# A change to a kernel

A Trainium2 kernel in Tile. Each change is traced through the code before it is run; then its result is given, and at the end why.

## The inputs

From the reference program:

~~~python
D_MODEL = 1024
BATCH = 1
SEQ = 1024
DEPTH = 2
D_MIX = D_MODEL
DN_HEADS = 4
DN_HEAD_DIM = 128
DN_WIDTH = DN_HEADS * DN_HEAD_DIM
DN_CONV = 4
CHUNK = 64
SC_WIDTH = D_MIX - DN_WIDTH
SC_GROUPS = 4
SC_GROUP_DIM = SC_WIDTH // SC_GROUPS
SC_CONV = 3
D_FF = ((8 * D_MODEL + 3 * 256 - 1) // (3 * 256)) * 256
W_IN_COLS = 4 * DN_WIDTH + 2 * DN_HEADS + 3 * SC_WIDTH
EPS = 1e-6
kernel_name = 'hybrid_gdn_shortconv_swiglu'
_drawn_inputs = setup_inputs
def setup_inputs(seed: int = 0) -> dict:
    key = jax.random.key(seed)
    ks = jax.random.split(key, 16)
    f32 = jnp.float32
    def nrm(k, shape, scale):
        return jax.random.normal(k, shape, f32) * scale
    def gain(k, shape):
        return 1.0 + 0.02 * jax.random.normal(k, shape, f32)
    x = nrm(ks[0], (BATCH, SEQ, D_MODEL), 1.0)
    norm1_g = gain(ks[1], (DEPTH, D_MODEL))
    w_in = nrm(ks[2], (DEPTH, D_MODEL, W_IN_COLS), D_MODEL ** -0.5)
    dn_conv_w = nrm(ks[3], (DEPTH, DN_CONV, 3 * DN_WIDTH), DN_CONV ** -0.5)
    dn_a_log = jnp.log(jax.random.uniform(ks[4], (DEPTH, DN_HEADS), f32, 1.0, 16.0))
    dt = jnp.exp(jax.random.uniform(ks[5], (DEPTH, DN_HEADS), f32, math.log(1e-3), math.log(1e-1)))
    dn_dt_bias = dt + jnp.log(-jnp.expm1(-dt))
    dn_norm_g = gain(ks[6], (DEPTH, DN_HEAD_DIM))
    sc_conv_w = nrm(ks[7], (DEPTH, SC_CONV, SC_WIDTH), SC_CONV ** -0.5)
    sc_norm_g = gain(ks[8], (DEPTH, SC_WIDTH))
    w_out = nrm(ks[9], (DEPTH, D_MIX, D_MODEL), D_MIX ** -0.5)
    norm2_g = gain(ks[10], (DEPTH, D_MODEL))
    ffn_w_gate = nrm(ks[11], (DEPTH, D_MODEL, D_FF), D_MODEL ** -0.5)
    ffn_w_up = nrm(ks[12], (DEPTH, D_MODEL, D_FF), D_MODEL ** -0.5)
    ffn_w_down = nrm(ks[13], (DEPTH, D_FF, D_MODEL), D_FF ** -0.5)
    final_norm_g = gain(ks[14], (D_MODEL,))
    return {'x': x, 'norm1_g': norm1_g, 'w_in': w_in, 'dn_conv_w': dn_conv_w,
            'dn_a_log': dn_a_log, 'dn_dt_bias': dn_dt_bias, 'dn_norm_g': dn_norm_g,
            'sc_conv_w': sc_conv_w, 'sc_norm_g': sc_norm_g, 'w_out': w_out,
            'norm2_g': norm2_g, 'ffn_w_gate': ffn_w_gate, 'ffn_w_up': ffn_w_up,
            'ffn_w_down': ffn_w_down, 'final_norm_g': final_norm_g}
def setup_inputs(seed=0):
    import zlib
    import numpy as np
    out = dict(_drawn_inputs(seed))
    spreads = {}
    factors = {'dn_norm_g': 5.197, 'sc_norm_g': 3.296, 'norm2_g': 3.07, 'final_norm_g': 2.871}
    for name, (base, spread) in spreads.items():
        noise = np.random.default_rng([zlib.crc32(name.encode()), seed]).standard_normal(out[name].shape)
        drawn = base * np.exp(spread * noise) if base else spread * noise
        out[name] = __import__('jax').numpy.asarray(drawn.astype(out[name].dtype))
    for name, factor in factors.items():
        out[name] = (out[name] * factor).astype(out[name].dtype)
    return out
~~~

## The kernel

This version passes the check below. Parts that the changes do not touch are left out, as marked.

~~~python
from contextlib import ExitStack
import concourse.bass as bass
import concourse.tile as tile
from concourse import mybir
from concourse.masks import make_identity
from concourse._compat import with_exitstack
F32 = mybir.dt.float32
F32R = mybir.dt.float32r
I32 = mybir.dt.int32
AF = mybir.ActivationFunctionType
ALU = mybir.AluOpType
AX = mybir.AxisListType
PSUM = bass.MemoryType.PSUM
DRAM = bass.MemoryType.DRAM
P = 128
T = 1024
D = 1024
KD = D // P
HALF = 512
NH = 4
NC = T // P
DFF = 2816
NF = DFF // P
EPS = 1e-6
BLK = 2
BASE = 32
NHB = 20
def dram_ap(t, offset, dims):
    a = t[:]
    return bass.AP(a.tensor, a.offset + offset, dims)
@with_exitstack
def tile_hybrid(ctx, tc, x, norm1_g, w_in, dn_conv_w, dn_a_log, dn_dt_bias, dn_norm_g,
                sc_conv_w, sc_norm_g, w_out, norm2_g, ffn_w_gate, ffn_w_up, ffn_w_down,
                final_norm_g, out):
    nc = tc.nc
    V, S, G, PE = nc.vector, nc.scalar, nc.gpsimd, nc.tensor
    dma = nc.sync.dma_start
    DEPTH = norm1_g.shape[0]
    const = ctx.enter_context(tc.tile_pool(name="const", bufs=1))
    ring = ctx.enter_context(tc.tile_pool(name="ring", bufs=4))
    hpool = ctx.enter_context(tc.tile_pool(name="hpool", bufs=NHB))
    sm = ctx.enter_context(tc.tile_pool(name="sm", bufs=2))
    wp = ctx.enter_context(tc.tile_pool(name="wp", bufs=1))
    pp = ctx.enter_context(tc.tile_pool(name="pp", bufs=1, space=PSUM))
    SB = {"y": 2, "th": 2, "pre": 2, "rb": 1, "x1": 2, "z": 4, "k": 5, "v": 1, "q": 5, "row": 1, "eta": 1,
          "sqp": 1, "kdec": 4, "v2": 4, "U": 4, "A": 4, "ub": 1, "yb": 1, "tb": 1, "Y": 4, "X": 1, "N": 1, "R": 1,
          "rr0": 1, "rr1": 1, "vn0": 1, "vn1": 1, "St": 6, "sqo": 1}
    PS = {"mm": 2, "fx": 1, "aux": 1, "ch0": 1, "ch1": 1, "o0": 1, "o1": 1}
    def sb(tag, name, shape=(P, HALF), dt=F32):
        return wp.tile(list(shape), dt, tag=tag, bufs=SB[tag], name=name)
    def ps_(tag, name, shape=(P, HALF)):
        return pp.tile(list(shape), F32, tag=tag, bufs=PS[tag], name=name)
    dram = ctx.enter_context(tc.tile_pool(name="dram", bufs=1, space=DRAM))
    ident = const.tile([P, P], F32, name="ident")
    make_identity(nc, ident)
    ones1 = const.tile([P, 1], F32, name="ones1")
    G.memset(ones1, 1.0)
    tri = const.tile([P, P], F32, name="tri")
    G.memset(tri, 1.0)
    G.affine_select(out=tri, in_=tri, compare_op=ALU.is_ge, fill=0.0, base=0,
                    pattern=[[1, P]], channel_multiplier=-1)
    nmask = {}
    for b in (32, 64):
        m = const.tile([P, P], F32, name=f"nmask{b}")
        G.memset(m, 0.0)
        for r in range(0, P, 2 * b):
            G.memset(m[r:r + b, r + b:r + 2 * b], -1.0)
        nmask[b] = m
    n_st1 = DEPTH * (8 + 8 + 48)
    n_st2 = DEPTH * (1 + 12 + 4)
    cst1 = const.tile([P, n_st1], F32, name="cst1")
    cst2 = const.tile([P, n_st2], F32, name="cst2")
    alog = const.tile([P, DEPTH, NH], F32, name="alog")
    dtb = const.tile([P, DEPTH, NH], F32, name="dtb")
    def c_norm1(l, k):
        return cst1[:, l * 8 + k:l * 8 + k + 1]
    def c_norm2(l, k):
        o = DEPTH * 8 + l * 8 + k
        return cst1[:, o:o + 1]
    def c_conv(l, j, c):
        o = DEPTH * 16 + l * 48 + j * 12 + c
        return cst1[:, o:o + 1]
    def c_og(l, k):
        o = l if k < 4 else DEPTH * 13 + l * 4 + (k - 4)
        return cst2[:, o:o + 1]
    def c_sconv(l, j, g):
        o = DEPTH + l * 12 + j * 4 + g
        return cst2[:, o:o + 1]
    xd = dram.tile([P, KD, T], F32, name="xd")
    od = [[dram.tile([P, HALF], F32, name=f"od{k}_{h}") for h in range(2)] for k in range(KD)]
    gd = [dram.tile([16, P], F32, name=f"gd{h}") for h in range(2)]
    USZ = 129 * 128
    ud = [dram.tile([4 * 129, 128], F32, name=f"ud{i}") for i in range(NH)]
    yd = [dram.tile([4 * 129, 128], F32, name=f"yd{i}") for i in range(NH)]
    wd = [dram.tile([4 * 129, 128], F32, name=f"wd{i}") for i in range(NH)]
    rd = [dram.tile([4, P], F32, name=f"rd{i}") for i in range(4)]
    NB = P // BASE
    def full_ap(t):
        return dram_ap(t, 0, [[128, 128], [USZ, 4], [1, 128]])
    def diag_ap(t):
        return dram_ap(t, 0, [[USZ // NB, 4 * NB], [128, BASE], [1, BASE]])
    def rsqrt(xin, shape, name, stream):
        y = sm.tile(shape, F32, tag=f"rs_y_{stream}", bufs=2, name=f"y_{name}")
        t = sm.tile(shape, F32, tag=f"rs_t_{stream}", bufs=1, name=f"t_{name}")
        h = sm.tile(shape, F32, tag=f"rs_h_{stream}", bufs=1, name=f"h_{name}")
        V.tensor_scalar(t.bitcast(I32), xin.bitcast(I32), 1, None, ALU.logical_shift_right)
        V.tensor_scalar(y.bitcast(I32), t.bitcast(I32), -1, 0x5F3759DF, ALU.mult, ALU.add)
        V.tensor_scalar(h, xin, -0.5, None, ALU.mult)
        for _ in range(3):
            V.tensor_tensor(t, y, y, ALU.mult)
            V.tensor_tensor(t, t, h, ALU.mult)
            V.scalar_tensor_tensor(y, t, 1.5, y, ALU.add, ALU.mult)
        return y
    def split_w(view, name, kd=KD, w=P):
        raw = ring.tile([P, kd, w], F32, tag="raw", bufs=3, name=f"raw_{name}")
        dma(raw, view)
        hi = ring.tile([P, kd, w], F32R, tag="whi", name=f"hi_{name}")
        lo = ring.tile([P, kd, w], F32R, tag="wlo", name=f"lo_{name}")
        S.copy(hi, raw)
        V.tensor_tensor(lo, raw, hi.bitcast(F32), ALU.subtract)
        return hi, lo
    def mm3(ps, w, m, n):
        for k in range(n):
            PE.matmul(ps, lhsT=w(k)[0], rhs=m(k)[0], start=k == 0, stop=False)
            PE.matmul(ps, lhsT=w(k)[0], rhs=m(k)[1], start=False, stop=False)
            PE.matmul(ps, lhsT=w(k)[1], rhs=m(k)[0], start=False, stop=k == n - 1)
    def hpair(name, k, half, ffn=False):
        if ffn and half == 1 and k == 2:
            t = sb("ub", f"hh_{name}_{k}", (P, 2, HALF), F32R)
            return t[:, 0, :], t[:, 1, :]
        if ffn and half == 1 and k > 2:
            return [sb(tag, f"h{p}_{name}_{k}", (P, HALF), F32R) for p, tag in (("hi", "k"), ("lo", "q"))]
        return [hpool.tile([P, HALF], F32R, tag="h", name=f"h{p}_{name}_{k}") for p in ("hi", "lo")]
    def row_r(ssq, name, stream="n"):
        m = sm.tile([P, 4], F32, tag="rr", bufs=2, name=f"rr_{name}")
        V.tensor_scalar(m, ssq, 1.0 / D, EPS, ALU.mult, ALU.add)
        y = sm.tile([P, 4], F32, tag="rowr", bufs=4, name=f"rowr_{name}")
        V.tensor_copy(y, rsqrt(m, [P, 4], name, stream))
        return y
    def make_h(xs, half, r, gain, tmp, bc, name, ffn=False):
        for c in range(4):
            PE.matmul(bc[:, c * P:(c + 1) * P], lhsT=r[:, c:c + 1].broadcast_to([P, P]), rhs=ident,
                      start=True, stop=True)
        res = []
        for k in range(KD):
            hi, lo = hpair(name, k, half, ffn)
            xk = xs(k)
            t = tmp(f"ht_{name}_{k}") if tmp else xk
            V.scalar_tensor_tensor(t, xk, gain(k), bc, ALU.mult, ALU.mult)
            S.copy(hi, t)
            (G if k % 2 else V).tensor_tensor(lo, t, hi.bitcast(F32), ALU.subtract)
            res.append((hi, lo))
        return res
    def wsl(w):
        return lambda k: (w[0][:, k, :], w[1][:, k, :])
    XT0 = ["U"] * 4 + ["row", "eta", "v", "sqp"]
    XT1 = ["Y"] * 4 + ["X", "N", "R", "sqo"]
    pre_w = {}
    def w_in_tile(l, c0, name, w=P):
        key = (l, name)
        if key not in pre_w:
            pre_w[key] = split_w(w_in[l][:, c0:c0 + w].rearrange("(k p) c -> p k c", p=P), name, w=w)
        return pre_w.pop(key)
    def w_in_early(l):
        for c0, name, w in ((2048, f"ba{l}_0", 8), (512, f"k{l}_0_0", P), (1024, f"v{l}_0_0", P)):
            pre_w[l, name] = split_w(w_in[l][:, c0:c0 + w].rearrange("(k p) c -> p k c", p=P), name, w=w)
    st1 = sb("rr0", "st1", (n_st1, P))
    st2 = sb("rr1", "st2", (n_st2, P))
    xts = []
    for c in range(4):
        xt = ring.tile([P, D], F32, tag="raw", bufs=3, name=f"xt_{c}") if c < 3 else sb("ub", f"xt_{c}", (P, D))
        dma(xt, x[0, c * P:(c + 1) * P, :])
        xts.append(xt)
    dma(st1[0:DEPTH * 8, :], norm1_g.rearrange("l (k p) -> (l k) p", p=P))
    dma(st1[DEPTH * 8:DEPTH * 16, :], norm2_g.rearrange("l (k p) -> (l k) p", p=P))
    dma(st1[DEPTH * 16:, :], dn_conv_w.rearrange("l j (c p) -> (l j c) p", p=P))
    dma(st2[0:DEPTH, :], dn_norm_g)
    dma(st2[DEPTH:DEPTH * 13, :], sc_conv_w.rearrange("l j (c p) -> (l j c) p", p=P))
    dma(st2[DEPTH * 13:, :], sc_norm_g.rearrange("l (c p) -> (l c) p", p=P))
    dma(alog, bass.AP(dn_a_log.tensor, dn_a_log.offset, [[0, P], [NH, DEPTH], [1, NH]]))
    dma(dtb, bass.AP(dn_dt_bias.tensor, dn_dt_bias.offset, [[0, P], [NH, DEPTH], [1, NH]]))
    xT0 = [sb(XT0[k], f"xT0_{k}") for k in range(KD)]
    ss = sm.tile([P, 4], F32, tag="ss0", name="ss0")
    for c, xt in enumerate(xts):
        sq = sb("yb", f"sq0_{c}", (P, D))
        S.activation(sq, xt, AF.Square, accum_out=ss[:, c:c + 1])
        for kk in range(2):
            ps = ps_(("ch0", "ch1", "o0", "o1")[(c * 2 + kk) % 4], f"xtp_{c}_{kk}", (P, 4, P))
            for k in range(4):
                PE.transpose(ps[:, k, :], xt[:, (kk * 4 + k) * P:(kk * 4 + k + 1) * P], ident)
            for k in range(4):
                (V.tensor_copy if k < 2 else S.copy)(xT0[kk * 4 + k][:, c * P:(c + 1) * P], ps[:, k, :])
    for st, cst, n in ((st1, cst1, n_st1), (st2, cst2, n_st2)):
        ps = ps_("aux", "cps")
        PE.transpose(ps[:, :n], st, ident[:n, :n])
        V.tensor_copy(cst, ps[:, :n])
    r = row_r(ss, "n1_0_0")
# ... lines 198 to 203 left out
    zero = sb("kdec", "zero", (P, 4, P))
    G.memset(zero, 0.0)
    for t in yd + wd:
        dma(full_ap(t), zero)
    rx1 = None
    for l in range(DEPTH):
        if True:
            w_l = w_in[l]
            hs = [h0, None]
            def tmp(tag, name, shape=(P, HALF)):
                return sb(tag, name, shape)
            def aux(name, shape=(P, HALF)):
                return ps_("aux", name, shape)
            def fx(name, shape=(P, HALF)):
                return ps_("fx", name, shape)
            def wcols(c0, n=P):
                return w_l[:, c0:c0 + n].rearrange("(k p) c -> p k c", p=P)
            beta = sm.tile([P, NC, NH], F32, tag="beta", name=f"beta{l}", bufs=1)
            gcum = sm.tile([P, NC, NH], F32, tag="gcum", name=f"gcum{l}", bufs=1)
            neta = sm.tile([P, NC, NH], F32, tag="neta", name=f"neta{l}", bufs=1)
            def ba(half):
                nm = f"{l}_{half}"
                wba = w_in_tile(l, 2048, f"ba{nm}", 8)
                ps = ps_("mm", f"ba_ps{nm}", (8, HALF))
                mm3(ps, wsl(wba), lambda k: hs[half][k], KD)
                rows = tmp("th", f"ba_rows{nm}", (8, HALF))
                S.copy(rows, ps)
                tp = fx(f"ba_tp{nm}", (P, 4, 8))
                for c in range(4):
                    PE.transpose(tp[:, c, :], rows[:, c * P:(c + 1) * P], ident[:8, :8])
                sh = [P, 4, NH]
                def st(tag):
                    return sm.tile(sh, F32, tag=f"ba_{tag}", bufs=1, name=f"{tag}{nm}")
                hsl4 = slice(half * 4, half * 4 + 4)
                e = st("e")
                V.tensor_scalar(e, tp[:, :, 0:NH], -87.0, None, ALU.max)
                S.activation(e, e, AF.Exp, scale=-1.0)
                V.tensor_scalar(e, e, 1.0, None, ALU.add)
                V.reciprocal(beta[:, hsl4, :], e)
                y, w, s, s2, p_ = st("y"), st("w"), st("s"), st("s2"), st("p")
                V.tensor_tensor(y, tp[:, :, NH:], dtb[:, l:l + 1, :].broadcast_to(sh), ALU.add)
                S.activation(w, y, AF.Abs)
                S.activation(w, w, AF.Exp, scale=-1.0)
                V.tensor_scalar(s, w, 2.0, None, ALU.add)
                V.reciprocal(s, s)
                V.tensor_tensor(s, s, w, ALU.mult)
                V.tensor_tensor(s2, s, s, ALU.mult)
                V.tensor_scalar(p_, s2, 2.0 / 17, 2.0 / 15, ALU.mult, ALU.add)
                for n in (13, 11, 9, 7, 5, 3, 1):
                    V.tensor_tensor(p_, p_, s2, ALU.mult)
                    V.tensor_scalar(p_, p_, 2.0 / n, None, ALU.add)
                V.tensor_tensor(p_, p_, s, ALU.mult)
                V.scalar_tensor_tensor(y, y, 0.0, p_, ALU.max, ALU.add)
                V.scalar_tensor_tensor(y, y, -1.0, alog[:, l:l + 1, :].broadcast_to(sh), ALU.mult, ALU.mult)
                gps = fx(f"gps{nm}")
                PE.matmul(gps[:, :16], lhsT=tri, rhs=y.rearrange("p c h -> p (c h)"), start=True, stop=True)
                V.tensor_copy(gcum[:, hsl4, :], gps[:, :16].rearrange("p (c h) -> p c h", h=NH))
                gtp = fx(f"gtp{nm}", (16, HALF))
                PE.transpose(gtp[:, :P], gcum[:, hsl4, :].rearrange("p c h -> p (c h)"), ident)
                grow = sm.tile([16, P], F32, tag="grow", bufs=1, name=f"grow{nm}")
                V.tensor_copy(grow, gtp[:, :P])
                dma(gd[half][:], grow)
                S.activation(neta[:, hsl4, :], gcum[:, hsl4, :], AF.Exp)
                V.tensor_scalar(neta[:, hsl4, :], neta[:, hsl4, :], -1.0, None, ALU.mult)
            def proj(w, half, name):
                ps = ps_("mm", f"ps_{name}")
                mm3(ps, wsl(w), lambda k: hs[half][k], KD)
                return ps
            halos = {}
            def halo_of(key):
                if key not in halos:
                    halos[key] = sm.tile([P, 3], F32, tag=f"halo{key}", bufs=1, name=f"halo{key}_{l}")
                return halos[key]
            def conv_silu(ps, chan, half, dst, name):
                halo = halo_of(f"c{chan}")
                pre = sb("pre", f"pre_{name}", (P, 3 + HALF))
# ... lines 280 to 293 left out
            def proj_kvq(hd, half):
                res = {}
                for ty, c0, ch in (("k", 512, 4), ("v", 1024, 8), ("q", 0, 0)):
                    nm = f"{ty}{l}_{hd}_{half}"
                    w = w_in_tile(l, c0 + hd * P, nm)
                    res[ty] = sb(ty, f"{ty}T_{nm}")
                    conv_silu(proj(w, half, nm), ch + hd, half, res[ty], nm)
                return res
            sh4 = [P, 4, P]
            def sumsq(ps, dst, nm, tag="sqp"):
                sq = tmp(tag, f"sq{nm}", sh4)
                S.activation(sq, ps, AF.Square)
                V.reduce_sum(dst, sq, axis=AX.X)
            def transposed(src, nm, bank=None):
                t = (bank or aux)(nm, sh4)
                for c in range(4):
                    PE.transpose(t[:, c, :], src[:, c * P:(c + 1) * P], ident)
                return t
            def prep(hd, half, pr):
                nm = f"{l}_{hd}_{half}"
                h4 = slice(half * 4, half * 4 + 4)
                def s4(tag):
                    return sm.tile([P, 4], F32, tag=f"d_{tag}", bufs=2, name=f"{tag}_{nm}")
                def s4k(tag):
                    return sm.tile([P, 4], F32, tag=f"d_{tag}", bufs=5, name=f"{tag}_{nm}")
# ... lines 319 to 329 left out
                for c in range(4):
                    S.activation(row[:, c, :], row[:, c, :], AF.Exp, bias=ngl[:, c:c + 1])
                sk, irk = s4("sk"), s4("irk")
                ktok = transposed(pr["k"], f"ktok_{nm}")
                kdec = sb("kdec", f"kdec_{nm}", sh4)
                S.copy(kdec, ktok)
                sumsq(kdec, sk, f"k_{nm}")
                V.tensor_scalar(sk, sk, 4 * EPS, None, ALU.add)
                rk = rsqrt(sk, [P, 4], f"rk{nm}", "k")
                V.tensor_tensor(irk, sk, rk, ALU.mult)
                c1, c2, kd = s4k("c1"), s4("c2"), s4("kd")
                V.tensor_tensor(kd, kdx, rk, ALU.mult)
                V.tensor_tensor(c1, beta[:, h4, hd], rk, ALU.mult)
                V.tensor_tensor(c2, c1, rk, ALU.mult)
                V.tensor_tensor(kdec, kdec, kd.unsqueeze(2).broadcast_to(sh4), ALU.mult)
                vtok = transposed(pr["v"], f"vtok_{nm}")
                v2 = sb("v2", f"v2_{nm}", sh4)
                V.scalar_tensor_tensor(v2, vtok, 0.5, irk.unsqueeze(2).broadcast_to(sh4), ALU.mult, ALU.mult)
                sq_, s_, s2_ = s4("sq"), s4k("s"), s4k("s2")
                qtok = transposed(pr["q"], f"qtok_{nm}")
                sumsq(qtok, sq_, f"q_{nm}")
                V.tensor_scalar(sq_, sq_, 4 * EPS, None, ALU.add)
                rq = rsqrt(sq_, [P, 4], f"rq{nm}", "q")
                V.tensor_scalar(s_, rq, 128.0 ** -0.5, None, ALU.mult)
                V.tensor_tensor(s2_, s_, s_, ALU.mult)
                U = sb("U", f"U_{nm}", sh4)
                A = sb("A", f"A_{nm}", sh4)
                for src, dst, sc in (("k", U, c2), ("q", A, rk)):
                    gp = aux(f"g{src}_{nm}", sh4)
                    for c in range(4):
                        cs = slice(c * P, (c + 1) * P)
                        PE.matmul(gp[:, c, :], lhsT=pr["k"][:, cs], rhs=pr[src][:, cs], start=True, stop=True)
                    for c in range(4):
                        V.scalar_tensor_tensor(dst[:, c, :], gp[:, c, :], sc[:, c:c + 1], row[:, c, :],
                                               ALU.mult, ALU.mult)
                G.tensor_tensor(pr["q"], pr["q"], eta.rearrange("p c i -> p (c i)"), ALU.mult)
                dma(full_ap(ud[hd]), U)
                pr.update(U=U, A=A, kdec=kdec, v2=v2, c1=c1, gl=gl, s=s_, s2=s2_)
            def invert(half, prs):
                B = BASE
                np_ = NH * 4 * NB
                ub = sb("ub", f"ub_{l}_{half}", (np_, B, B))
                yb = sb("yb", f"yb_{l}_{half}", (np_, B, B))
                tb = sb("tb", f"tb_{l}_{half}", (np_, B * B // 4))
                for hd in range(NH):
                    dma(ub[hd * 4 * NB:(hd + 1) * 4 * NB], diag_ap(ud[hd]))
                G.memset(yb, 0.0)
                G.affine_select(out=yb, in_=yb, compare_op=ALU.not_equal, fill=1.0, base=0,
                                pattern=[[1, B], [-1, B]], channel_multiplier=0)
                for j in range(B - 1):
                    r_, n = j + 1, B - 1 - j
                    t = tb[:, :r_ * n].rearrange("p (r n) -> p r n", n=n)
                    V.tensor_tensor(t, yb[:, :r_, j:j + 1].broadcast_to([np_, r_, n]),
                                    ub[:, j:j + 1, j + 1:].broadcast_to([np_, r_, n]), ALU.mult)
                    V.tensor_tensor(yb[:, :r_, j + 1:], yb[:, :r_, j + 1:], t, ALU.subtract)
                V.tensor_copy(ub, yb.rearrange("p r c -> p c r"))
                for hd in range(NH):
                    sl = slice(hd * 4 * NB, (hd + 1) * 4 * NB)
                    dma(diag_ap(wd[hd]), ub[sl])
                    dma(diag_ap(yd[hd]), yb[sl])
                for hd in range(NH):
                    nm = f"{l}_{hd}_{half}"
                    U = prs[hd]["U"]
                    Y = sb("Y", f"Y_{nm}", sh4)
                    X = sb("X", f"X_{nm}", sh4)
                    dma(X, full_ap(wd[hd]))
                    dma(Y, full_ap(yd[hd]))
                    for b in (32, 64):
                        N = sb("N", f"N{b}_{nm}", sh4)
                        G.tensor_tensor(N, U, nmask[b].unsqueeze(1).broadcast_to(sh4), ALU.mult)
                        rp = aux(f"rp{b}_{nm}", sh4)
                        for c in range(4):
                            PE.matmul(rp[:, c, :], lhsT=N[:, c, :], rhs=X[:, c, :], start=True, stop=True)
                        R = sb("R", f"R{b}_{nm}", sh4)
                        S.copy(R, rp)
                        def blk(t, o):
                            return t.rearrange("p c (m e i) -> p c m e i", e=2, i=b)[:, :, :, o, :]
                        if b < 64:
                            xp = aux(f"xp{b}_{nm}", sh4)
                            for c in range(4):
                                PE.matmul(xp[:, c, :], lhsT=Y[:, c, :], rhs=R[:, c, :], start=True, stop=True)
                            V.tensor_tensor(blk(X, 0), blk(xp, 0), blk(X, 0), ALU.add)
                        yp = aux(f"yp{b}_{nm}", sh4)
                        for c in range(4):
                            PE.matmul(yp[:, c, :], lhsT=R[:, c, :], rhs=Y[:, c, :], start=True, stop=True)
                        V.tensor_tensor(blk(Y, 1), blk(yp, 1), blk(Y, 1), ALU.add)
                    prs[hd]["Y"] = Y
            state = {}
            def chain(hd, half, pr):
                nm = f"{l}_{hd}_{half}"
                op = ps_(f"o{hd % 2}", f"op_{nm}", sh4)
                for c in range(4):
                    first = half == 0 and c == 0
                    last = half == 1 and c == 3
                    cs = slice(c * P, (c + 1) * P)
                    St = state.get(hd)
                    def chp(n):
                        return ps_(f"ch{hd % 2}", f"{n}_{nm}_{c}", (P, P))
                    if first:
                        rr = pr["v2"][:, c, :]
                    else:
                        cp = chp("kS")
                        PE.matmul(cp, lhsT=pr["k"][:, cs], rhs=St, start=True, stop=True)
                        rr = sb(f"rr{hd % 2}", f"rr_{nm}_{c}", (P, P))
                        V.scalar_tensor_tensor(rr, cp, neta[:, half * 4 + c, hd:hd + 1], pr["v2"][:, c, :],
                                               ALU.mult, ALU.add)
                    cp = chp("TR")
                    PE.matmul(cp, lhsT=pr["Y"][:, c, :], rhs=rr, start=True, stop=True)
                    vn = sb(f"vn{hd % 2}", f"vn_{nm}_{c}", (P, P))
                    V.tensor_scalar(vn, cp, pr["c1"][:, c:c + 1], None, ALU.mult)
                    if not last:
                        cp = chp("SU")
                        PE.matmul(cp, lhsT=pr["kdec"][:, c, :], rhs=vn, start=True, stop=True)
                        Sn = sb("St", f"S_{nm}_{c}", (P, P))
                        if first:
                            V.tensor_copy(Sn, cp)
                        else:
                            V.scalar_tensor_tensor(Sn, St, pr["gl"][:, c:c + 1], cp, ALU.mult, ALU.add)
                        state[hd] = Sn
                    if not first:
                        PE.matmul(op[:, c, :], lhsT=pr["q"][:, cs], rhs=St, start=True, stop=False)
                    PE.matmul(op[:, c, :], lhsT=pr["A"][:, c, :], rhs=vn, start=first, stop=True)
                mo = sm.tile([P, 4], F32, tag="d_mo", bufs=2, name=f"mo_{nm}")
                sumsq(op, mo, f"o_{nm}", "sqo")
                V.tensor_tensor(mo, mo, pr["s2"], ALU.mult)
                V.tensor_scalar(mo, mo, 1.0 / P, EPS, ALU.mult, ALU.add)
                ro = rsqrt(mo, [P, 4], f"ro{nm}", "o")
                V.scalar_tensor_tensor(mo, pr["s"], 0.5, ro, ALU.mult, ALU.mult)
                on = sb("v2", f"on_{nm}", sh4)
                V.tensor_tensor(on, op, mo.unsqueeze(2).broadcast_to(sh4), ALU.mult)
                pr["on"] = on
            def zproj(hd, half, pr):
                nm = f"z{l}_{hd}_{half}"
                w = split_w(wcols(1536 + hd * P), nm)
                ps = proj(w, half, nm)
                th = tmp("th", f"th_{nm}")
                S.activation(th, ps, AF.Tanh, scale=0.5)
                z = tmp("z", f"z_{nm}")
                V.scalar_tensor_tensor(z, th, 1.0, ps, ALU.add, ALU.mult)
                pr["z"] = z
            def gate(hd, half, pr):
                nm = f"{l}_{hd}_{half}"
                z = pr["z"]
                ot = transposed(pr["on"].rearrange("p c i -> p (c i)"), f"ot_{nm}")
                V.tensor_tensor(z, ot.rearrange("p c i -> p (c i)"), z, ALU.mult)
                dma(od[hd][half][:], z)
            def sconv(g, half):
# ... lines 477 to 483 left out
                pre = sb("pre", f"pre_{nm}", (P, 3 + HALF))
                halo = halo_of(f"s{g}")
                if half == 0:
                    G.memset(pre[:, 0:2], 0.0)
                else:
                    V.tensor_copy(pre[:, 0:2], halo[:, 0:2])
                V.tensor_tensor(pre[:, 2:2 + HALF], ps, gc, ALU.mult)
                if half == 0:
                    V.tensor_copy(halo[:, 0:2], pre[:, HALF:HALF + 2])
                y = tmp("y", f"y_{nm}")
                V.tensor_scalar(y, pre[:, 0:HALF], c_sconv(l, 0, g), None, ALU.mult)
                for j in range(1, 3):
                    V.scalar_tensor_tensor(y, pre[:, j:j + HALF], c_sconv(l, j, g), y, ALU.mult, ALU.add)
                wb = split_w(wcols(2056 + g * P), f"b{nm}")
                ps = proj(wb, half, f"b{nm}")
                V.tensor_tensor(y, ps, y, ALU.mult)
                sq = tmp("th", f"sq_{nm}")
                S.activation(sq, y, AF.Square)
                sp = fx(f"sp_{nm}")
                for c in range(4):
                    PE.matmul(sp[:, c:c + 1], lhsT=sq[:, c * P:(c + 1) * P], rhs=ones1, start=True, stop=True)
                m = sm.tile([P, 4], F32, tag="s_m", bufs=2, name=f"m_{nm}")
                V.tensor_scalar(m, sp[:, 0:4], 1.0 / P, EPS, ALU.mult, ALU.add)
                r = rsqrt(m, [P, 4], f"r_{nm}", "s")
                rp = fx(f"rt_{nm}", (4, HALF))
                PE.transpose(rp[:, :P], r, ident)
                rrow = sm.tile([4, P], F32, tag="rrow", bufs=2, name=f"rrow_{nm}")
                V.tensor_copy(rrow, rp[:, :P])
                rs = rd[(g * 2 + half) % 4]
                dma(rs[:], rrow)
                rb = tmp("rb", f"rb_{nm}")
                dma(rb, dram_ap(rs, 0, [[0, P], [1, HALF]]))
                V.tensor_tensor(y, y, rb, ALU.mult)
                dma(od[4 + g][half][:], y)
            def x_half1():
                ss = sm.tile([P, 4], F32, tag="ss0", name="ss0_1")
                s2 = sm.tile([P, 4, 2], F32, tag="ss1", bufs=1, name="ss1_1")
                for c in range(4):
                    xt = ring.tile([P, D], F32, tag="raw", bufs=3, name=f"xt1_{c}")
                    dma(xt, x[0, HALF + c * P:HALF + (c + 1) * P, :])
                    for kk in range(2):
                        sq = tmp("th", f"sq1_{c}_{kk}")
# ... lines 526 to 536 left out
                    def xs1(k):
                        t = tmp("x1", f"x1_{l}_{k}")
                        dma(t, xd[:, k, HALF:])
                        return t
# ... lines 541 to 557 left out
        if True:
            xT = [None, None]
            last_layer = l + 1 == DEPTH
            def xs(k, half, xT=xT):
                return xT[half][k]
            def accum_sq(acc, src, first, name):
                if first:
                    S.activation(acc, src, AF.Square)
                else:
                    sq = sb("th", f"sq_{name}")
                    S.activation(sq, src, AF.Square)
                    V.tensor_tensor(acc, acc, sq, ALU.add)
            def psx(name, shape=(P, HALF)):
                return ps_("fx", name, shape)
            def stats(acc, name):
                sp = psx(f"sp_{name}")
                for c in range(4):
                    PE.matmul(sp[:, c:c + 1], lhsT=acc[:, c * P:(c + 1) * P], rhs=ones1, start=True, stop=True)
                return row_r(sp[:, 0:4], name)
# ... lines 577 to 591 left out
                acc = sb("pre", f"acc2_{nm}")
# ... lines 593 to 604 left out
            def gate_up(b):
                n = min(BLK, NF - b * BLK)
                ws, hid = [], []
                for i in range(n):
                    m = b * BLK + i
                    cs = slice(m * P, (m + 1) * P)
                    ws.append((split_w(ffn_w_gate[l][:, cs].rearrange("(k p) c -> p k c", p=P), f"g{l}_{m}"),
                               split_w(ffn_w_up[l][:, cs].rearrange("(k p) c -> p k c", p=P), f"u{l}_{m}")))
                    hid.append([[sb(tag, f"f{tag}{l}_{m}", (P, HALF), F32R) for tag in tags]
                                for tags in (("kdec", "v2"), ("A", "z"))])
                order = [(half, i) for half in range(2) for i in range(n)]
                if b > 0:
                    order.sort(key=lambda t: (t[1], t[0]))
                for half, i in order:
                    nm = f"{l}_{b}_{i}_{half}"
                    pg = ps_(f"ch{cnt[0] % 2}", f"pg{nm}")
                    mm3(pg, wsl(ws[i][0]), lambda k: h2[half][k], KD)
                    sg = sb("x1", f"sg{nm}")
                    S.activation(sg, pg, AF.Silu)
                    pu = ps_(f"o{cnt[0] % 2}", f"pu{nm}")
                    cnt[0] += 1
                    mm3(pu, wsl(ws[i][1]), lambda k: h2[half][k], KD)
                    hf = sb("th", f"hf{nm}")
                    V.tensor_tensor(hf, pu, sg, ALU.mult)
                    hi, lo = hid[i][half]
                    S.copy(hi, hf)
                    V.tensor_tensor(lo, hf, hi.bitcast(F32), ALU.subtract)
                return hid
            def down(b, hid, acc):
                n = len(hid)
                wdn = [split_w(ffn_w_down[l][(b * BLK + i) * P:(b * BLK + i + 1) * P, :].rearrange(
                    "p (k c) -> p k c", c=P), f"d{l}_{b}_{i}") for i in range(n)]
                for half in range(2):
                    for d in range(KD):
                        ps = ps_(("mm", "mm", "aux")[cnt[1] % 3], f"pd{l}_{b}_{d}_{half}")
                        cnt[1] += 1
                        mm3(ps, lambda i: (wdn[i][0][:, d, :], wdn[i][1][:, d, :]),
                            lambda i: hid[i][half], n)
                        V.tensor_tensor(xs(d, half), ps, xs(d, half), ALU.add)
                        if acc is not None:
                            accum_sq(acc[half], xs(d, half), d == 0, f"1_{l}_{half}_{d}")
                    if acc is not None:
                        end(half, acc)
            def end(half, acc):
                nonlocal h0, rx1
                r = stats(acc[half], f"n1_{l + 1}_{half}")
                if not last_layer:
                    for k in range(KD):
                        dma(xd[:, k, half * HALF:(half + 1) * HALF], xs(k, half))
                    if half == 0:
                        w_in_early(l + 1)
                        h0 = make_h(lambda k: xs(k, 0), 0, r, lambda k: c_norm1(l + 1, k), lambda n: sb("y", n),
                                    psx(f"bc1_{l + 1}_0"), f"n1_{l + 1}_0")
                    else:
                        rx1 = r
                    return
                for c in range(4):
                    ts_ = slice(half * HALF + c * P, half * HALF + (c + 1) * P)
                    tl = slice(c * P, (c + 1) * P)
                    xt = ring.tile([P, D], F32, tag="raw", bufs=3, name=f"xo_{half}_{c}")
                    for kk in range(2):
                        ps = ps_(("ch0", "ch1", "o0", "o1")[(c * 2 + kk) % 4], f"fp_{half}_{c}_{kk}", (P, 4, P))
                        for k in range(4):
                            PE.transpose(ps[:, k, :], xs(kk * 4 + k, half)[:, tl], ident)
                        V.scalar_tensor_tensor(xt[:, kk * HALF:(kk + 1) * HALF], ps.rearrange("p k i -> p (k i)"),
                                               r[:, c:c + 1], fgain[:, kk * HALF:(kk + 1) * HALF], ALU.mult, ALU.mult)
                    dma(out[0, ts_, :], xt)
            acc = [sb("pre", f"acc1_{l}_{h}") for h in range(2)]
            if last_layer:
                fgain = sb("yb", "fgain", (P, D))
                dma(fgain, bass.AP(final_norm_g.tensor, final_norm_g.offset, [[0, P], [1, D]]))
            nb = (NF + BLK - 1) // BLK
            hid = gate_up(0)
            for b in range(nb):
                nxt = gate_up(b + 1) if b + 1 < nb else None
                down(b, hid, acc if b + 1 == nb else None)
                hid = nxt
_INS = ['x', 'norm1_g', 'w_in', 'dn_conv_w', 'dn_a_log', 'dn_dt_bias', 'dn_norm_g', 'sc_conv_w',
        'sc_norm_g', 'w_out', 'norm2_g', 'ffn_w_gate', 'ffn_w_up', 'ffn_w_down', 'final_norm_g']
_OUTS = [((1, 1024, 1024), 'float32')]
def kernel(**inputs):
# ... lines 686 to 692 left out
    for name in _INS:
        a = _np.ascontiguousarray(inputs[name])
        arrays[f"in_{name}_dram"] = a
        args.append(nc.dram_tensor(f"in_{name}_dram", a.shape, _mybir.dt.from_np(a.dtype), kind="ExternalInput").ap())
    for i, (shape, dtype) in enumerate(_OUTS):
        dt = _mybir.dt.from_np(_np.dtype(dtype))
        args.append(nc.dram_tensor(f"out_{i}_dram", shape, dt, kind="ExternalOutput").ap())
# ... lines 700 to 705 left out
~~~

## The check

Each version is built for the chip and then run in the instruction-level simulator with its race detector on. The run must end, and the outputs must be finite and agree with the reference within bounds. A version can fail by a data race, a semaphore race, a deadlock, NaN or inf, wrong values, a read of memory that it has not written, or a refusal by the build. The simulator fills memory that was never written with NaN and refuses most reads of bytes that still belong to an earlier tile. Tile gives a tile its slot at its first write; tiles of one tag take their slots in the order in which the code first writes them, while other ready work may be reordered; a deadlock over slots is found when the kernel is built.

## Change 1, to the kernel above

~~~diff
--- before.py
+++ after.py
@@ -43,7 +43,7 @@
     wp = ctx.enter_context(tc.tile_pool(name="wp", bufs=1))
     pp = ctx.enter_context(tc.tile_pool(name="pp", bufs=1, space=PSUM))
     SB = {"y": 2, "th": 2, "pre": 2, "rb": 1, "x1": 2, "z": 4, "k": 5, "v": 1, "q": 5, "row": 1, "eta": 1,
-          "sqp": 1, "kdec": 4, "v2": 4, "U": 4, "A": 4, "ub": 1, "yb": 1, "tb": 1, "Y": 4, "X": 1, "N": 1, "R": 1,
+          "sqp": 1, "kdec": 4, "v2": 4, "U": 4, "A": 4, "ub": 1, "yb": 1, "tb": 1, "Y": 4, "X": 1, "N": 1, "R": 2,
           "rr0": 1, "rr1": 1, "vn0": 1, "vn1": 1, "St": 6, "sqo": 1}
     PS = {"mm": 2, "fx": 1, "aux": 1, "ch0": 1, "ch1": 1, "o0": 1, "o1": 1}
     def sb(tag, name, shape=(P, HALF), dt=F32):
@@ -59,15 +59,8 @@
     G.memset(tri, 1.0)
     G.affine_select(out=tri, in_=tri, compare_op=ALU.is_ge, fill=0.0, base=0,
                     pattern=[[1, P]], channel_multiplier=-1)
-    nmask = {}
-    for b in (32, 64):
-        m = const.tile([P, P], F32, name=f"nmask{b}")
-        G.memset(m, 0.0)
-        for r in range(0, P, 2 * b):
-            G.memset(m[r:r + b, r + b:r + 2 * b], -1.0)
-        nmask[b] = m
     n_st1 = DEPTH * (8 + 8 + 48)
-    n_st2 = DEPTH * (1 + 12 + 4)
+    n_st2 = DEPTH * (1 + 12 + 4) + KD
     cst1 = const.tile([P, n_st1], F32, name="cst1")
     cst2 = const.tile([P, n_st2], F32, name="cst2")
     alog = const.tile([P, DEPTH, NH], F32, name="alog")
@@ -111,13 +104,13 @@
             V.tensor_tensor(t, t, h, ALU.mult)
             V.scalar_tensor_tensor(y, t, 1.5, y, ALU.add, ALU.mult)
         return y
-    def split_w(view, name, kd=KD, w=P):
+    def split_w(view, name, kd=KD, w=P, eng=None):
         raw = ring.tile([P, kd, w], F32, tag="raw", bufs=3, name=f"raw_{name}")
         dma(raw, view)
         hi = ring.tile([P, kd, w], F32R, tag="whi", name=f"hi_{name}")
         lo = ring.tile([P, kd, w], F32R, tag="wlo", name=f"lo_{name}")
         S.copy(hi, raw)
-        V.tensor_tensor(lo, raw, hi.bitcast(F32), ALU.subtract)
+        (eng or V).tensor_tensor(lo, raw, hi.bitcast(F32), ALU.subtract)
         return hi, lo
     def mm3(ps, w, m, n):
         for k in range(n):
@@ -154,7 +147,7 @@
     def wsl(w):
         return lambda k: (w[0][:, k, :], w[1][:, k, :])
     XT0 = ["U"] * 4 + ["row", "eta", "v", "sqp"]
-    XT1 = ["Y"] * 4 + ["X", "N", "R", "sqo"]
+    XT1 = ["Y"] * 4 + ["X", "R", "R", "sqo"]
     pre_w = {}
     def w_in_tile(l, c0, name, w=P):
         key = (l, name)
@@ -162,8 +155,14 @@
             pre_w[key] = split_w(w_in[l][:, c0:c0 + w].rearrange("(k p) c -> p k c", p=P), name, w=w)
         return pre_w.pop(key)
     def w_in_early(l):
-        for c0, name, w in ((2048, f"ba{l}_0", 8), (512, f"k{l}_0_0", P), (1024, f"v{l}_0_0", P)):
-            pre_w[l, name] = split_w(w_in[l][:, c0:c0 + w].rearrange("(k p) c -> p k c", p=P), name, w=w)
+        raw = sm.tile([P, KD, 8], F32, tag="ba_raw", bufs=1, name=f"raw_ba{l}")
+        dma(raw, w_in[l][:, 2048:2056].rearrange("(k p) c -> p k c", p=P))
+        both = sm.tile([P, KD, 16], F32R, tag="ba_w", bufs=1, name=f"w_ba{l}")
+        S.copy(both[:, :, 0:8], raw)
+        G.tensor_tensor(both[:, :, 8:16], raw, both[:, :, 0:8].bitcast(F32), ALU.subtract)
+        pre_w[l, "ba"] = both
+        for c0, name in ((512, f"k{l}_0_0"), (1024, f"v{l}_0_0")):
+            pre_w[l, name] = split_w(w_in[l][:, c0:c0 + P].rearrange("(k p) c -> p k c", p=P), name, eng=G)
     st1 = sb("rr0", "st1", (n_st1, P))
     st2 = sb("rr1", "st2", (n_st2, P))
     xts = []
@@ -176,7 +175,8 @@
     dma(st1[DEPTH * 16:, :], dn_conv_w.rearrange("l j (c p) -> (l j c) p", p=P))
     dma(st2[0:DEPTH, :], dn_norm_g)
     dma(st2[DEPTH:DEPTH * 13, :], sc_conv_w.rearrange("l j (c p) -> (l j c) p", p=P))
-    dma(st2[DEPTH * 13:, :], sc_norm_g.rearrange("l (c p) -> (l c) p", p=P))
+    dma(st2[DEPTH * 13:DEPTH * 17, :], sc_norm_g.rearrange("l (c p) -> (l c) p", p=P))
+    dma(st2[DEPTH * 17:, :], final_norm_g.rearrange("(k p) -> k p", p=P))
     dma(alog, bass.AP(dn_a_log.tensor, dn_a_log.offset, [[0, P], [NH, DEPTH], [1, NH]]))
     dma(dtb, bass.AP(dn_dt_bias.tensor, dn_dt_bias.offset, [[0, P], [NH, DEPTH], [1, NH]]))
     xT0 = [sb(XT0[k], f"xT0_{k}") for k in range(KD)]
@@ -221,16 +221,25 @@
             beta = sm.tile([P, NC, NH], F32, tag="beta", name=f"beta{l}", bufs=1)
             gcum = sm.tile([P, NC, NH], F32, tag="gcum", name=f"gcum{l}", bufs=1)
             neta = sm.tile([P, NC, NH], F32, tag="neta", name=f"neta{l}", bufs=1)
+            ba_w = [None]
             def ba(half):
                 nm = f"{l}_{half}"
-                wba = w_in_tile(l, 2048, f"ba{nm}", 8)
-                ps = ps_("mm", f"ba_ps{nm}", (8, HALF))
-                mm3(ps, wsl(wba), lambda k: hs[half][k], KD)
-                rows = tmp("th", f"ba_rows{nm}", (8, HALF))
+                if half == 0:
+                    ba_w[0] = pre_w.pop((l, "ba"))
+                wba = ba_w[0]
+                ps = ps_("mm", f"ba_ps{nm}", (16, HALF))
+                for k in range(KD):
+                    for p in range(2):
+                        PE.matmul(ps, lhsT=wba[:, k, :], rhs=hs[half][k][p], start=k + p == 0, stop=k + p == KD)
+                rows = tmp("th", f"ba_rows{nm}", (16, HALF))
                 S.copy(rows, ps)
-                tp = fx(f"ba_tp{nm}", (P, 4, 8))
+                tp2 = fx(f"ba_tp{nm}", (P, 4, 16))
                 for c in range(4):
-                    PE.transpose(tp[:, c, :], rows[:, c * P:(c + 1) * P], ident[:8, :8])
+                    PE.transpose(tp2[:, c, :], rows[:, c * P:(c + 1) * P], ident[:16, :16])
+                tph = sm.tile([P, 4, 8], F32, tag="ba_tph", bufs=1, name=f"ba_tph{nm}")
+                tp = sm.tile([P, 4, 8], F32, tag="ba_tp", bufs=1, name=f"ba_tps{nm}")
+                V.tensor_copy(tph, tp2[:, :, 8:16])
+                V.tensor_tensor(tp, tp2[:, :, 0:8], tph, ALU.add)
                 sh = [P, 4, NH]
                 def st(tag):
                     return sm.tile(sh, F32, tag=f"ba_{tag}", bufs=1, name=f"{tag}{nm}")
@@ -342,9 +351,6 @@
                 V.tensor_tensor(c1, beta[:, h4, hd], rk, ALU.mult)
                 V.tensor_tensor(c2, c1, rk, ALU.mult)
                 V.tensor_tensor(kdec, kdec, kd.unsqueeze(2).broadcast_to(sh4), ALU.mult)
-                vtok = transposed(pr["v"], f"vtok_{nm}")
-                v2 = sb("v2", f"v2_{nm}", sh4)
-                V.scalar_tensor_tensor(v2, vtok, 0.5, irk.unsqueeze(2).broadcast_to(sh4), ALU.mult, ALU.mult)
                 sq_, s_, s2_ = s4("sq"), s4k("s"), s4k("s2")
                 qtok = transposed(pr["q"], f"qtok_{nm}")
                 sumsq(qtok, sq_, f"q_{nm}")
@@ -352,6 +358,9 @@
                 rq = rsqrt(sq_, [P, 4], f"rq{nm}", "q")
                 V.tensor_scalar(s_, rq, 128.0 ** -0.5, None, ALU.mult)
                 V.tensor_tensor(s2_, s_, s_, ALU.mult)
+                vtok = transposed(pr["v"], f"vtok_{nm}")
+                v2 = sb("v2", f"v2_{nm}", sh4)
+                V.scalar_tensor_tensor(v2, vtok, 0.5, irk.unsqueeze(2).broadcast_to(sh4), ALU.mult, ALU.mult)
                 U = sb("U", f"U_{nm}", sh4)
                 A = sb("A", f"A_{nm}", sh4)
                 for src, dst, sc in (("k", U, c2), ("q", A, rk)):
@@ -391,28 +400,37 @@
                     nm = f"{l}_{hd}_{half}"
                     U = prs[hd]["U"]
                     Y = sb("Y", f"Y_{nm}", sh4)
-                    X = sb("X", f"X_{nm}", sh4)
-                    dma(X, full_ap(wd[hd]))
+                    X = sb("X", f"X_{nm}", (P, 4, 64))
+                    dma(X[0:64], dram_ap(wd[hd], 0, [[128, 64], [USZ, 4], [1, 64]]))
+                    dma(X[64:96, :, 0:32], dram_ap(wd[hd], 64 * 129, [[128, 32], [USZ, 4], [1, 32]]))
                     dma(Y, full_ap(yd[hd]))
-                    for b in (32, 64):
-                        N = sb("N", f"N{b}_{nm}", sh4)
-                        G.tensor_tensor(N, U, nmask[b].unsqueeze(1).broadcast_to(sh4), ALU.mult)
-                        rp = aux(f"rp{b}_{nm}", sh4)
-                        for c in range(4):
-                            PE.matmul(rp[:, c, :], lhsT=N[:, c, :], rhs=X[:, c, :], start=True, stop=True)
-                        R = sb("R", f"R{b}_{nm}", sh4)
-                        S.copy(R, rp)
-                        def blk(t, o):
-                            return t.rearrange("p c (m e i) -> p c m e i", e=2, i=b)[:, :, :, o, :]
-                        if b < 64:
-                            xp = aux(f"xp{b}_{nm}", sh4)
-                            for c in range(4):
-                                PE.matmul(xp[:, c, :], lhsT=Y[:, c, :], rhs=R[:, c, :], start=True, stop=True)
-                            V.tensor_tensor(blk(X, 0), blk(xp, 0), blk(X, 0), ALU.add)
-                        yp = aux(f"yp{b}_{nm}", sh4)
-                        for c in range(4):
-                            PE.matmul(yp[:, c, :], lhsT=R[:, c, :], rhs=Y[:, c, :], start=True, stop=True)
-                        V.tensor_tensor(blk(Y, 1), blk(yp, 1), blk(Y, 1), ALU.add)
+                    rp = aux(f"rp32_{nm}", (P, 4, 32))
+                    for c in range(4):
+                        for o in (0, 64):
+                            i0, i1 = slice(o, o + 32), slice(o + 32, o + 64)
+                            PE.matmul(rp[i1, c, :], lhsT=U[i0, c, i1], rhs=X[i0, c, 0:32], start=True, stop=True)
+                    R = sb("R", f"R32_{nm}", (P, 4, 32))
+                    for o in (32, 96):
+                        S.activation(R[o:o + 32], rp[o:o + 32], AF.Copy, scale=-1.0)
+                    yp = aux(f"yp32_{nm}", (P, 2, 4, 32))
+                    for c in range(4):
+                        for o in (0, 64):
+                            i0, i1 = slice(o, o + 32), slice(o + 32, o + 64)
+                            PE.matmul(yp[i0, 0, c, :], lhsT=R[i1, c, :], rhs=Y[i1, c, i1], start=True, stop=True)
+                        PE.matmul(yp[32:64, 1, c, :], lhsT=Y[32:64, c, 32:64], rhs=R[32:64, c, :],
+                                  start=True, stop=True)
+                    V.tensor_copy(X[32:64, :, 0:32], yp[32:64, 1, :, :])
+                    for o in (0, 64):
+                        V.tensor_copy(Y[o:o + 32, :, o + 32:o + 64], yp[o:o + 32, 0, :, :])
+                    rp = aux(f"rp64_{nm}", (P, 4, 64))
+                    for c in range(4):
+                        PE.matmul(rp[64:, c, :], lhsT=U[0:64, c, 64:], rhs=X[0:64, c, :], start=True, stop=True)
+                    R = sb("R", f"R64_{nm}", (P, 4, 64))
+                    S.activation(R[64:], rp[64:], AF.Copy, scale=-1.0)
+                    yp = aux(f"yp64_{nm}", (P, 4, 64))
+                    for c in range(4):
+                        PE.matmul(yp[0:64, c, :], lhsT=R[64:, c, :], rhs=Y[64:, c, 64:], start=True, stop=True)
+                    V.tensor_copy(Y[0:64, :, 64:], yp[0:64])
                     prs[hd]["Y"] = Y
             state = {}
             def chain(hd, half, pr):
@@ -497,13 +515,9 @@
                 wb = split_w(wcols(2056 + g * P), f"b{nm}")
                 ps = proj(wb, half, f"b{nm}")
                 V.tensor_tensor(y, ps, y, ALU.mult)
-                sq = tmp("th", f"sq_{nm}")
-                S.activation(sq, y, AF.Square)
-                sp = fx(f"sp_{nm}")
-                for c in range(4):
-                    PE.matmul(sp[:, c:c + 1], lhsT=sq[:, c * P:(c + 1) * P], rhs=ones1, start=True, stop=True)
                 m = sm.tile([P, 4], F32, tag="s_m", bufs=2, name=f"m_{nm}")
-                V.tensor_scalar(m, sp[:, 0:4], 1.0 / P, EPS, ALU.mult, ALU.add)
+                sumsq(transposed(y, f"sp_{nm}", fx), m, f"_{nm}", "th")
+                V.tensor_scalar(m, m, 1.0 / P, EPS, ALU.mult, ALU.add)
                 r = rsqrt(m, [P, 4], f"r_{nm}", "s")
                 rp = fx(f"rt_{nm}", (4, HALF))
                 PE.transpose(rp[:, :P], r, ident)
@@ -643,6 +657,10 @@
                         V.tensor_tensor(xs(d, half), ps, xs(d, half), ALU.add)
                         if acc is not None:
                             accum_sq(acc[half], xs(d, half), d == 0, f"1_{l}_{half}_{d}")
+                            if last_layer:
+                                t = sb(("k", "q")[d % 2], f"xg_{half}_{d}")
+                                S.activation(t, xs(d, half), AF.Copy, scale=cst2[:, DEPTH * 17 + d:DEPTH * 17 + d + 1])
+                                xg[half].append(t)
                     if acc is not None:
                         end(half, acc)
             def end(half, acc):
@@ -665,14 +683,15 @@
                     for kk in range(2):
                         ps = ps_(("ch0", "ch1", "o0", "o1")[(c * 2 + kk) % 4], f"fp_{half}_{c}_{kk}", (P, 4, P))
                         for k in range(4):
-                            PE.transpose(ps[:, k, :], xs(kk * 4 + k, half)[:, tl], ident)
-                        V.scalar_tensor_tensor(xt[:, kk * HALF:(kk + 1) * HALF], ps.rearrange("p k i -> p (k i)"),
-                                               r[:, c:c + 1], fgain[:, kk * HALF:(kk + 1) * HALF], ALU.mult, ALU.mult)
+                            PE.transpose(ps[:, k, :], xg[half][kk * 4 + k][:, tl], ident)
+                        xo, pf = xt[:, kk * HALF:(kk + 1) * HALF], ps.rearrange("p k i -> p (k i)")
+                        if kk:
+                            S.activation(xo, pf, AF.Copy, scale=r[:, c:c + 1])
+                        else:
+                            V.tensor_scalar(xo, pf, r[:, c:c + 1], None, ALU.mult)
                     dma(out[0, ts_, :], xt)
             acc = [sb("pre", f"acc1_{l}_{h}") for h in range(2)]
-            if last_layer:
-                fgain = sb("yb", "fgain", (P, D))
-                dma(fgain, bass.AP(final_norm_g.tensor, final_norm_g.offset, [[0, P], [1, D]]))
+            xg = [[], []]
             nb = (NF + BLK - 1) // BLK
             hid = gate_up(0)
             for b in range(nb):
~~~

### Trace

**Step 1. Hunks in order.**
- `SB["R"]` goes 1 to 2. Tag N keeps its entry.
- The `nmask` tiles go; `n_st2` grows by `KD` to 42 columns.
- `split_w` gains `eng`.
- `XT1` swaps "N" for a second "R".
- `w_in_early` builds a 16-column `both` tile (sm tags `ba_raw`, `ba_w`) and splits k and v on GpSimd.
- `st2` gains rows 34 to 41 from `final_norm_g`.
- `ba` uses `pre_w.pop((l, "ba"))`, 16 matmuls, `tp2` in fx, and `tph`/`tp` in sm.
- `prep` moves the `vtok`/`v2` lines after the q statistics.
- `invert` is rewritten with sub-array matmuls on banks from aux.
- `sconv` takes its sum of squares through `transposed` in fx.
- `down`/`end` use `xg` in tags k and q; `fgain` goes.

**Step 2. Space.** Padding to 32 bytes is assumed.
- ring: 3×4096 + 8×4096 = 45056. hpool: 20×2048 = 40960.
- wp: 49 slots of 2048 = 100352; pre 2×2080 = 4160; ub and yb 8192; tb 1024; rr and vn 2048; St 3072. Together 118848.
- const before: 512+32+512+1024+512+160+32+32 = 2816.
- sm, from printed lines plus three small tiles inferred in `prep`, is about 4960.

The old total is about 212640, against about 208 KiB (about 212,800). The change removes 1024 of masks, adds 256+512+128+128 = 1024 in sm, and moves `cst2` from 160 to 192. The unused N slot pays for the second R. Net growth is 32 bytes, giving about 212672. It fits by only about 150 bytes, with the sm part resting on a few unseen tiles.

**Step 3. Is `cst2` fully written?** Rows 0–1, 2–25, 26–33 and 34–41 of `st2` are each written by a DMA, the last by `st2[DEPTH * 17:, :]`. The transpose `ident[:n, :n]` with n = 42 puts row 34+d in column 34+d, which is the column `down` reads. Closed.

**Step 4. The `ba` matmuls.** `start=k + p == 0` holds only at k=0, p=0. `stop=k + p == KD` needs 8, and only k=7, p=1 gives it. Rows 0–7 collect high weights times hi and lo; rows 8–15 collect low weights times both. `V.tensor_tensor(tp, tp2[:, :, 0:8], tph, ALU.add)` adds them. It has one PSUM input, since `tph` was copied to SBUF; the Trainium skill's PSUM page allows VectorE at most one. Columns 0–3 and 4–7 of `tp` serve beta and dt as before. The product gains only the lo×lo term.

Does `(l, "ba")` exist? For layer 1, `end(0)` of layer 0 calls `w_in_early(1)`. For layer 0 the call must lie in lines 198 to 203, which are left out. The pop has no fallback, so this rests on an unseen call. The tile has one slot; layer 0's last reader is `ba(1)`, traced long before `w_in_early(1)`. The `G.tensor_tensor` calls touch SBUF only.

**Step 5. What do the new X loads hold?** `diag_ap` steps USZ/4 = 4128 = 32×129, so block m sits at row and column 32m. The first X load takes rows 0–63, columns 0–63: W00, W11, and zeros from the startup `dma(full_ap(t), zero)`. The second, at offset 64×129 (row 64, column 64), puts W22 in X[64:96, :, 0:32]. Nothing reads X[96:128] or X[64:96, :, 32:64]: at b=32 the reads are X[0:32] and X[64:96], columns 0:32; at b=64 they are X[0:64].

**Step 6. Algebra for c=0.**
- o=0: `rp[32:64] = U[0:32, 32:64]ᵀ X[0:32, 0:32]`, negated into R, where the old N carried the −1.
- The old xp block (1,0) is Y11ᵀR; the new `yp[32:64, 1, c, :]` is `Y[32:64, 32:64]ᵀ R[32:64]`. It replaces a zero block of X, so a copy equals the old add.
- The old yp block (0,1) is RᵀY11, matched by `yp[i0, 0, c, :]` with `Y[i1, c, i1]`.
- o=64: the same at rows 64 and 96. X's second pair is never updated, and at b=64 only X[0:64] is used.
- b=64: `rp[64:]` contracts partitions 0–63, and `yp[0:64]` contracts R[64:] with Y[64:, 64:], including the new Y[64:96, 96:128].

The four chunks repeat this; the algebra agrees.

**Step 7. Are unwritten parts of R or PSUM read?** R32 is written on 32–63 and 96–127 and read as `R[i1]` and `R[32:64]`. `yp` index 0 is written and read on quadrants 0 and 2; index 1 on quadrant 1 only. R64 and `yp64` use matching halves. Every read range has its writer.

**Step 8. Do row tiles collide in one bank?** The rp32 matmuls use row tile 0 into quadrant 1 and row tile 64 into quadrant 3. yp32 uses row 32 into quadrants 0 and 1, and row 96 into quadrant 2. No quadrant receives two row tiles in one PSUM tile. The skill's PSUM page measures the collision per bank × quadrant, though it also quotes a warning that different row tiles may not share a bank at the same time; the Tile guidance repeats it per bank. The quadrants being separate answers the measured form; the stricter form stays as a risk. Each matmul has `start=True, stop=True`, so clearing bits harms no open sum. Start partitions 0/32/64/96 match the operands, which the TensorE page requires. The next aux tile waits for the readers of the previous one.

**Step 9. R and XT1 slots.** R32 then R64 take the two slots; the next head's R32 waits for its slot's earlier matmuls, which need nothing later. As residual tiles, the two "R" entries fill both slots after `invert` is done, and the next layer's R waits for them.

**Step 10. The `prep` order.** aux has one bank: ktok, qtok, vtok, gk, gq in turn. `v` has one slot and is now freed after the q statistics, but `proj_kvq` has already traced q, so vtok waits on nothing after it. `irk` and `rk` are not reallocated between. No cycle arises.

**Step 11. `sconv`.** `transposed(y, ..., fx)` gives tokens by c by channels; reducing the last axis gives [P, 4], the same 128-channel sum that the `ones1` product gave. fx is freed by the Square before `rt` writes. The th count is unchanged. Some head lines are left out.

**Step 12. `xg` slots.** k and q each have five slots, holding the five h2 pairs of half 1 (k = 3..7). Their last reader is `gate_up(10)`, traced before `down(10)`. Half 0 takes four k and four q; half 1's d=0 takes the fifth k, and d=2 waits for half 0's tile, freed by transposes in `end(0)`, which is traced earlier. At d=7 the fourth q reuses a slot freed likewise. No deadlock.

Values: x·gain is transposed, then scaled by r; the statistics still use unscaled `xs`. The [P,1] scale is a legal ACTIVATE operand. The two halves of `xt` are disjoint.

**Step 13. Forecast.** No printed line yields a fault. The riskiest new access is the pair of row tiles writing one aux bank; `PE.matmul(rp[i1, c, :], ...)` keeps them in separate quadrants. Below it come the thin SBUF margin and the unseen layer-0 call. A pass is expected.

Verdict before the run: it passes the check (chance of passing: 80 in 100).

### Result

The version deadlocked.

~~~text
DeadlockException: Deadlock detected!
Tile yb_0_1_3901 (needed by I-3907, InstMemset from kernel.py::385) is waiting for a slot of tag 'yb' of pool 'wp' (bufs=1); all of that tag's slots are held by yb_0_0_1509.
Tile w0_0_383 (needed by I-388, InstActivation from kernel.py::254) is waiting for a slot of tag 'ba_w' of pool 'sm' (bufs=1); all of that tag's slots are held by w_ba0_259.
Tile gq_0_0_0_646 (needed by I-647, InstMatmult from kernel.py::370) is waiting for a slot of tag 'aux' of pool 'pp' (bufs=1); all of that tag's slots are held by gk_0_0_0_637.
Tile xt1_3_1466 (needed by I-1467, InstDMACopy from kernel.py::537) is waiting for a slot of tag 'raw' of pool 'ring' (bufs=3); all of that tag's slots are held by xt1_0_1400, xt1_1_1422, xt1_2_1444.
Tile vT_v0_2_0_955 (needed by I-993, InstTensorScalarPtr from kernel.py::302) is waiting for a slot of tag 'v' of pool 'wp' (bufs=1); all of that tag's slots are held by vT_v0_1_0_708.
Tile pre_sc0_1_0_2281 (needed by I-2283, InstMemset from kernel.py::505) is waiting for a slot of tag 'pre' of pool 'wp' (bufs=2); all of that tag's slots are held by pre_q0_3_0_1274, pre_sc0_0_0_2142.
Tile y_q0_3_0_1278 (needed by I-1279, InstTensorScalarPtr from kernel.py::297) is waiting for a slot of tag 'y' of pool 'wp' (bufs=2); all of that tag's slots are held by y_v0_2_0_986, y_v0_3_0_1233.
If the tiles on a line above must be live at the same time, raise bufs= for their tag or give some of them another tag.
  line 719, in kernel: with _tile.TileContext(nc) as tc:
~~~

## Trying a fix

The second line of the message is the root: `w0_0_383`, needed by I-388, waits for tag `ba_w` of pool `sm`, whose one slot `w_ba0_259` holds. `w_in_early` gives that tag to `both`, while `st(tag)` in `ba` builds `f"ba_{tag}"`, so `st("w")` asks for the same slot. `both` is kept in `ba_w[0]` and read again by the matmuls of `ba(1)`. The Abs activation of `ba(0)` therefore waits for `ba(1)`, which is traced later and likely needs slots and banks held up behind `beta` and `gcum`. The other lines are work queued behind that. With `both` kept for `ba(1)`, the weights and the scratch are live together, so the repair tried here separates them. Renaming the tag of `both` does so; a second buffer would cost 512 bytes per slot. `ba_raw`, `ba_tph` and `ba_tp` match no `st` tag.

~~~diff
--- before.py
+++ after.py
@@ -158,5 +158,5 @@
         raw = sm.tile([P, KD, 8], F32, tag="ba_raw", bufs=1, name=f"raw_ba{l}")
         dma(raw, w_in[l][:, 2048:2056].rearrange("(k p) c -> p k c", p=P))
-        both = sm.tile([P, KD, 16], F32R, tag="ba_w", bufs=1, name=f"w_ba{l}")
+        both = sm.tile([P, KD, 16], F32R, tag="ba_both", bufs=1, name=f"w_ba{l}")
         S.copy(both[:, :, 0:8], raw)
         G.tensor_tensor(both[:, :, 8:16], raw, both[:, :, 0:8].bitcast(F32), ALU.subtract)
~~~

`both` keeps its own slot until `ba(1)` has read it, and `w0_0` gets the 64-byte slot it had before the change, so the wait disappears. The next layer's `both` waits only for matmuls traced earlier. The split adds 64 bytes, which the trace's total of about 212672 against about 212,800 already counts. Thin space, left-out lines and faults hidden behind the deadlock, chiefly the sub-array matmuls of `invert`, remain the risks; a pass is more likely than not. Chance of passing: 84 in 100.

The patched version passed the check.

The run confirms that separate tags for `both` and `w` remove the deadlock. It does not prove the likely links to the other waits, which rest partly on left-out lines, nor any one hunk of the change alone; the patched version was not run on a chip. The patch cures the fault for the check. It keeps the whole change, adds no order and gives up only the 64 bytes that the sharing had saved.

## Why change 1 failed

The deciding rule is Tile's: tiles of one pool with the same tag share its `bufs` slots, whatever code writes them, and a slot is free only after its tile's last use. With `bufs=1`, a tile kept for a later call blocks a scratch tile of the same tag that an earlier call needs. The first kernel was protected because its ba weights came from `split_w`, under the ring tags `raw`, `whi` and `wlo`.

On a chip. The build stops while the instructions are being ordered, so no program exists and nothing reaches a chip.

The trace in hindsight. Step 4 went wrong by omission. It says "The tile has one slot; layer 0's last reader is `ba(1)`, traced long before `w_in_early(1)`", which compares `both` only with its own next copy in layer 1. Step 1 had written down `ba_w`, yet the names that `st` builds were not expanded and compared with it.

Step 2 repeats the error: it adds 512 bytes for a new tag. `ba_w` already held 64 bytes, so by the trace's own count sm grew by 960 in the failing version, and the total falls by 32 bytes instead of rising by 32. The 1024 fits the patched version.

Step 4's unseen layer-0 call did exist, since `w_ba0_259` is in the message. The risks of steps 2 and 8, the thin space and the row tiles sharing a bank, are also in the patched version and did not fail its check. Step 13's "No printed line yields a fault" is false as well, since both lines that make the tag `ba_w` are printed.

To carry over. When a change adds a tile tag to an existing pool, expand every f-string tag in that pool and compare the names, then check whether a tile of a shared tag has its first write while other tiles fill all of that tag's slots, and whether their remaining readers depend on work that comes after that write.
